# A change to a kernel

A Trainium2 kernel in raw Bass. Each change is traced through the code before it is run; then its result is given, and at the end why.

## The inputs

From the reference program:

~~~python
D_MODEL = 1024
BATCH = 1
SEQ = 512
DEPTH = 2
GRID_W = 64
CTX_LEN = 256
N_Q_HEADS = 8
N_KV_HEADS = 2
HEAD_DIM = 64
ATTN_WIDTH = N_Q_HEADS * HEAD_DIM
KV_WIDTH = N_KV_HEADS * HEAD_DIM
Q_BLOCK = 128
ROPE_THETA = 10000.0
POOL_WINDOWS = (2, 4, 8, 16)
N_POOL_GROUPS = 4
POOL_GROUP_DIM = 128
POOL_WIDTH = N_POOL_GROUPS * POOL_GROUP_DIM
MIX_IN_WIDTH = ATTN_WIDTH + 2 * KV_WIDTH + POOL_WIDTH
MIX_OUT_WIDTH = ATTN_WIDTH + POOL_WIDTH
CONV_WIDTH = D_MODEL
CONV_K = 3
N_EXPERTS = 16
EXPERT_FF = 1024
CAPACITY_FACTOR = 2
NORM_EPS = 1e-6
DEEPNORM_ALPHA = (2 * DEPTH) ** 0.25
DEEPNORM_BETA = (8 * DEPTH) ** -0.25
LRU_WIDTH = D_MODEL // 2
LRU_BLOCKS = 8
LRU_BLOCK = LRU_WIDTH // LRU_BLOCKS
CONV_WIDTH_2 = 4
LRU_C = 8.0
RET_HEADS = 8
RET_DIM = 64
RET_WIDTH = RET_HEADS * RET_DIM
RET_CHUNK = 128
RET_THETA = 10000.0
AB_IN = 2 * LRU_WIDTH + 4 * RET_WIDTH
AB_OUT = LRU_WIDTH + RET_WIDTH
NSA_HEADS = 16
NSA_KV_GROUPS = 4
NSA_HEAD_DIM = 64
CMP_LEN = 32
SLC_LEN = 64
def setup_inputs(seed=0):
    out = dict(first_inputs(seed))
    for name, value in second_inputs(seed + 1).items():
        if name != "x":
            out[name + "_2"] = value
    return out
def setup_inputs(seed=0):
    import zlib
    import numpy as np
    out = dict(_drawn_inputs(seed))
    spreads = {}
    factors = {'ctx': 8.0,
     'c_ctx': 3.017,
     'b_mod': 5.708,
     'q_norm_g': 8.0,
     'k_norm_g': 8.0,
     'pool_scale': 8.0,
     'attn_norm_2': 5.291,
     'gate_a_b_2': 8.0,
     'gate_x_b_2': 8.0,
     'cmp_pe_k_2': 64.0,
     'cmp_pe_v_2': 64.0,
     'ffn_norm_2': 5.931,
     'final_norm_2': 32.632}
    for name, (base, spread) in spreads.items():
        noise = np.random.default_rng([zlib.crc32(name.encode()), seed]).standard_normal(out[name].shape)
        drawn = base * np.exp(spread * noise) if base else spread * noise
        out[name] = __import__('jax').numpy.asarray(drawn.astype(out[name].dtype))
    for name, factor in factors.items():
        out[name] = (out[name] * factor).astype(out[name].dtype)
    return out
~~~

## The kernel

This version passes the check below. Parts that the changes do not touch are left out, as marked.

~~~python
from contextlib import ExitStack
import numpy as np
import concourse.bass as bass
from concourse import mybir
F32 = mybir.dt.float32
F32R = mybir.dt.float32r
ALU = mybir.AluOpType
ACT = mybir.ActivationFunctionType
AX = mybir.AxisListType.X
P = 128
D = 1024
S = 512
NT = S // P
NC = D // P
CTX = 256
DH = 64
E = 16
# ... lines 18 to 24 left out
HALF = 512
# ... lines 26 to 35 left out
class Lane:
# ... lines 37 to 40 left out
        self.eng, self.n, self.seen = eng, 0, {}
    def wait_ge(self, sem, value):
        if value > self.seen.get(sem.name, 0):
            self.seen[sem.name] = value
            self.eng.wait_ge(sem, value)
    def last(self):
        return self.sem, self.n
    def mark(self, *names):
        self.n += 1
        for name in names:
            self.k.note(name, self.sem, self.n)
        return self.sem, 1
    def end(self, stage):
        self.k.note(("end", stage, self.name), self.sem, self.n)
# ... lines 55 to 61 left out
    def take(self, T, job, ring=(0, 8), n=1):
        lo, hi = ring
        at = -(-self.turn.get(ring, 0) // n) * n
        self.turn[ring] = at + n
        i = lo + at % (hi - lo)
        for b in range(i, i + n):
            if self.holder[b] is not None:
                freed = self.k.every("free", *self.holder[b])
                assert freed or self.k.counting, self.holder[b]
                for sem, value in freed:
                    T.wait_ge(sem, value)
            self.holder[b] = job
        self.place[job] = (i, n)
        return self.of(job)
    def of(self, job):
        i, n = self.place[job]
        return self.ap[:, i, :] if n == 1 else self.ap[:, i:i + n, :]
class Arena:
    def __init__(self, nc, offset, words):
        self.nc, self.offset, self.words, self.at, self.made = nc, offset, words, 0, 0
    def place(self, at, shape, dtype=F32):
# ... lines 83 to 100 left out
class Ring:
# ... lines 102 to 106 left out
        self.slots = list(range(len(self.base)))
# ... lines 108 to 116 left out
        self.slots = [i for i in self.slots if i < len(self.base)]
    def load(self, Y, key, src):
        self.load_parts(Y, key, src.shape[1], src.shape[2], [(slice(0, P), slice(0, src.shape[1]), src)])
    def load_parts(self, Y, key, chunks, cols, parts):
# ... lines 121 to 131 left out
        for q, c, src in parts:
            Y.eng.dma_start(view[q, c], src).then_inc(sem, 16)
class Units:
# ... lines 135 to 143 left out
        for key, src, _ in self.plan:
# ... lines 145 to 148 left out
        key, src, take = self.plan[i]
# ... lines 150 to 154 left out
        view, hi, lo = self.views(i)
# ... lines 156 to 159 left out
        view, hi, lo = self.views(i)
        key = self.plan[i][0]
# ... lines 162 to 165 left out
    def ready(self, T, i):
        T.wait_ge(*self.k.at("unit split", self.n0 + i))
        return self.views(i)[1:]
def tt(V, out, a, b, op, *names):
    V.wait_ge(*V.last())
    V.eng.tensor_tensor(out, a, b, op).then_inc(*V.mark(*names))
def ts(V, out, a, s1, s2, op0, op1, *names):
    V.wait_ge(*V.last())
    if op1 is None:
        V.eng.tensor_scalar(out, a, s1, None, op0).then_inc(*V.mark(*names))
    else:
        V.eng.tensor_scalar(out, a, s1, s2, op0, op1).then_inc(*V.mark(*names))
def stt(V, out, a, s, b, op0, op1, *names):
    V.wait_ge(*V.last())
    V.eng.scalar_tensor_tensor(out, a, s, b, op0, op1).then_inc(*V.mark(*names))
def reduce(V, out, in_, op, *names):
    V.wait_ge(*V.last())
    V.eng.tensor_reduce(out, in_, AX, op).then_inc(*V.mark(*names))
def recip(V, out, in_, *names):
    V.wait_ge(*V.last())
    V.eng.reciprocal(out, in_).then_inc(*V.mark(*names))
def fill(V, out, value, *names):
    V.wait_ge(*V.last())
    V.eng.memset(out, value).then_inc(*V.mark(*names))
def copy(V, out, in_, *names):
    V.wait_ge(*V.last())
    V.eng.tensor_copy(out, in_).then_inc(*V.mark(*names))
def act(A, out, in_, fn, *names, **kw):
    A.wait_ge(*A.last())
    A.eng.activation(out, in_, fn, **kw).then_inc(*A.mark(*names))
def evac(lane, out, in_, *names):
    if lane.name == "act":
        act(lane, out, in_, ACT.Copy, *names)
    else:
        copy(lane, out, in_, *names)
def mm(T, out, lhsT, rhs, start, stop, *names):
    ins = T.eng.matmul(out, lhsT, rhs, start=start, stop=stop)
    if names:
        ins.then_inc(*T.mark(*names))
# ... lines 205 to 209 left out
def tr(T, k, out, in_, *names):
    n = in_.shape[0]
    ins = T.eng.transpose(out, in_, k.ident[0:n, 0:n])
    if names:
        ins.then_inc(*T.mark(*names))
# ... lines 215 to 249 left out
class Kernel:
# ... lines 251 to 257 left out
        self.T, self.V, self.A, self.G, self.Y = (
            Lane(self, n, self.sem(f"{n}_done")) for n in ("pe", "dve", "act", "pool", "sync"))
        self.psum = Psum(self, ctx.enter_context(nc.psum_tensor("psum", [P, 8, HALF], F32))[:, :, :])
# ... lines 261 to 283 left out
    def at(self, *name):
        got = self.table.get(name)
        if got is None:
            assert self.counting or name[0] == "unit used" and name[1] < 0, name
            return self.T.sem, 0
        assert len(got) == 1, name
        return got[0]
# ... lines 291 to 295 left out
    def loads(self, G, key, pairs):
        if key not in self.load_sems:
            self.load_sems[key] = self.sem(f"{key}_loaded")
        sem = self.load_sems[key]
        for out, in_ in pairs:
            G.eng.dma_start(out, in_).then_inc(sem, 16)
        self.note(("loaded", key), sem, 16 * len(pairs))
def rows(w, c0, c1, n0, n1):
# ... lines 304 to 306 left out
def long_chunk(c):
    return slice(HALF * (c // 4) + c % 4, HALF * (c // 4 + 1), 4)
# ... lines 309 to 328 left out
def feature_bank(k, T, units, i, j, x, job, last, ring=(0, 8)):
    hi, lo = units.ready(T, i)
    s = slice(j * P, (j + 1) * P)
    bank = k.psum.take(T, job, ring)
# ... lines 333 to 338 left out
    at = 0
# ... lines 340 to 344 left out
def token_pe(k, T, units, tiles, job, width, total, ring=(0, 8), between=None):
# ... lines 346 to 348 left out
        hi, lo = units.ready(T, i)
# ... lines 350 to 376 left out
    def act(self, A):
        k, m = self.k, self.mods[0]
        A.wait_ge(*k.at("cond zero"))
        A.wait_ge(*k.at("loaded", "cond"))
        for i in range(2):
            act(A, m["cond"][:, :, i], m["raw"][:, i, :], ACT.Silu, ("cond", i))
class Modulation(Nothing):
# ... lines 384 to 387 left out
        self.key = ("mod", layer)
# ... lines 389 to 396 left out
    def products(self, T, j, ring=None):
# ... lines 398 to 401 left out
        bank = k.psum.take(T, (*self.key, j), ring or self.ring)
# ... lines 403 to 407 left out
    def part(self, j):
        return self.m["part"][:, j % 2, :]
    def sums(self, T, i, ring=None):
# ... lines 411 to 413 left out
        bank = k.psum.take(T, (*self.key, "sum", i), ring or self.ring)
# ... lines 415 to 418 left out
    def part_out(self, lane, j, before=None):
# ... lines 420 to 431 left out
        bank = k.psum.of((*self.key, "sum", i)).rearrange("p (n g r) -> p n r g", n=4, g=4)
# ... lines 433 to 451 left out
class FirstModulation(Modulation):
    FIRST = 4
    BANKS, SUMS = (4, 6), (6, 8)
    def part(self, j):
        return self.parts[:, j - 2, :] if j in (2, 3) else self.m["part"][:, j % 2, :]
    def pair_pe(self, T, i):
        for j in (i, i + 2):
            self.products(T, j, self.BANKS)
        for j in (i, i + 2):
            self.sums(T, j, self.SUMS)
    def pair_dve(self, V, i):
        if i == 0:
            self.bias_dve(V)
        self.part_out(V, i + 2)
        for j in (i, i + 2):
            self.sum_out(V, j)
    def rest_pe(self, T, j):
# ... lines 469 to 476 left out
    for half in range(2):
        T.wait_ge(*k.at("diag", key))
        T.wait_ge(*k.at("ones"))
        bank = k.psum.take(T, (key, "spread", half), (0, 7))
# ... lines 481 to 483 left out
class PostNorm(Nothing):
    def __init__(self, k, key, gate_cols, gain_name, bias_name, layer):
        self.k, self.key, self.gate_cols, self.layer = k, key, gate_cols, layer
        self.names = gain_name, bias_name
        self.gain, self.bias = k.arena(D), k.arena(D)
# ... lines 489 to 504 left out
    def combine(self, V, t, half):
        k = self.k
        job = (self.key, "out", t, half)
        zb = self.z_of(t, half)
        V.wait_ge(*k.at("full", *job))
        tt(V, zb, k.psum.of(job), self.row[:, half * HALF:(half + 1) * HALF], ALU.mult, ("free", *job))
        stt(V, zb, k.h[:, t, half * HALF:(half + 1) * HALF], ALPHA, zb, ALU.mult, ALU.add)
        return zb
# ... lines 513 to 527 stand in the diff
        if t >= self.z.shape[1]:
            V.wait_ge(*k.at(self.key, "h", t - self.z.shape[1]))
        for half in range(2):
            x = self.combine(V, t, half)
            V.wait_ge(*V.last())
            V.eng.bn_stats(self.st[:, b, half, :], x).then_inc(*V.mark())
        V.wait_ge(*V.last())
        V.eng.bn_aggr(self.mv[:, b, :], self.st[:, b, :, :]).then_inc(*V.mark())
        inverse_root_a(V, self.r[:, b, :], self.mv[:, b, 1:2], 1.0, (self.key, "var", t))
    def finish(self, V, t):
        b = t % 2
        V.wait_ge(*self.k.at(self.key, "root", t))
        recip(V, self.r[:, b, :], self.r[:, b, :])
        stt(V, self.mv[:, b, 1:2], self.mv[:, b, 0:1], -1.0, self.r[:, b, :], ALU.mult, ALU.mult, (self.key, "shift", t))
    def gained(self, V, t):
        k = self.k
        V.wait_ge(*k.at(self.key, "norm", t))
        if t == 0:
            V.wait_ge(*k.at("loaded", f"{self.key}_gain"))
        if t < NT - 1:
            tt(V, self.z_of(t), self.z_of(t), self.gain, ALU.mult, (self.key, "gained", t))
# ... lines 549 to 556 stand in the diff
        A.wait_ge(*k.at(self.key, "var", t))
        act(A, self.r[:, b, :], self.r[:, b, :], ACT.Sqrt, (self.key, "root", t))
        A.wait_ge(*k.at(self.key, "shift", t))
        self.normal(A, t, self.r[:, b, :], self.mv[:, b, 1:2])
    def normal(self, A, t, scale, bias):
# ... lines 562 to 575 stand in the diff
        self.names = gain_name, bias_name
        self.gain, self.bias, self.z = memory.gain, memory.bias, memory.z
        self.st, self.mv, self.r = memory.st, memory.mv, memory.r
    def combine(self, V, t, half):
# ... lines 580 to 585 stand in the diff
            names = [("free", *job)] + ([(self.key, "norm", t)] if half else [])
            if t >= self.z.shape[1]:
                A.wait_ge(*self.k.at(self.key, "h", t - self.z.shape[1]))
            act(A, self.z_of(t, half), self.k.psum.of(job), ACT.Identity, *names, scale=scale, bias=bias)
def project_out_sync(k, Y, key, w):
    for half in range(2):
        k.ring.load(Y, (key, half), rows(w, 0, NC, half * HALF, (half + 1) * HALF))
def project_out_tile(k, T, key, xT, t):
    for half in range(2):
        T.wait_ge(*k.at("landed", (key, half)))
        w = k.ring.pieces[(key, half)]
        job = (key, "out", t, half)
        bank = k.psum.take(T, job, (0, 7))
# ... lines 599 to 603 left out
class MixerOut(Nothing):
    def __init__(self, k, key, before, m, w, xT, gain, bias, layer, heads=False):
        self.k, self.key, self.before, self.w, self.xT, self.heads = k, key, before, w, xT, heads
        self.norm = PostNorm(k, key, m["cols"][:, 16:24, 0], gain, bias, layer)
        self.next = None
    def sync(self, Y):
# ... lines 610 to 612 left out
        own = self.w[0:HALF].rearrange("(i g d) n -> i d g n", i=2, g=4)
        for half in range(2):
# ... lines 615 to 629 left out
        self.next.turn_pe(T, NT - 1)
        self.next.logits_pe(T, NT - 1)
    def act(self, A):
# ... lines 633 to 643 stand in the diff
    def dve(self, V):
        self.k.fence(V, self.before)
# ... lines 646 to 648 left out
        self.norm.norms_dve(V, lambda V: self.next.turned_out(V, NT - 2, 1))
# ... lines 650 to 662 left out
def rotate(V, x0, x1, out0, out1, cos, sin, tmp, shape, read=(), done=()):
    n, heads, half = shape
# ... lines 665 to 682 left out
class AttnInputs(Nothing):
    KEY = "attn in"
    KV, FILL, TURN, Q = (0, 3), (2, 4), (0, 2), (4, 8)
    NK = (CTX + S) // P
    PAD = 16
    def __init__(self, k, m, first, cat):
        self.k, self.m, self.first = k, m, first
# ... lines 690 to 699 left out
        self.half = k.arena.place(cat + 6 * S, (2, HALF))
        first.parts = self.inv
# ... lines 702 to 718 left out
    def pool(self, G):
# ... lines 720 to 730 left out
        G.eng.memset(self.pad, 0.0).then_inc(*G.mark(("pad zero",)))
# ... lines 732 to 796 left out
        for half in range(2):
# ... lines 798 to 835 left out
        at = 0 if what == "k" else 16 + 16 * what[1]
        return self.st[:, at:at + n]
    def root(self, A, what, n):
        s = self.stat(what, n)
        A.wait_ge(*self.k.at("mean square", what))
# ... lines 841 to 846 left out
        for half in range(2):
# ... lines 848 to 907 left out
class Attention(Nothing):
# ... lines 909 to 915 left out
        k.arena.at = inputs.heads_end
# ... lines 917 to 926 left out
    def pool(self, G):
# ... lines 928 to 933 left out
        for g in range(4):
# ... lines 935 to 941 left out
            means, own = x.dbl[:, (g + 1) % 2, 0:S], x.pad[:, g, PAD:PAD + S]
# ... lines 943 to 952 left out
        last = len(self.steps)
# ... lines 954 to 994 left out
        job = ("pt", n, i, k0)
# ... lines 996 to 1006 left out
        for job in ((n, 0, 0), (n, 0, 4), (n, 1, 0)):
            T.wait_ge(*k.at("free", "pt", *job))
        bank = k.psum.take(T, ("values", g), self.TURNED)
# ... lines 1010 to 1013 left out
    def act(self, A):
        k = self.k
        k.fence(A, AttnInputs.KEY)
        last = len(self.steps)
        for n in range(last + 3):
            if 2 <= n < last + 2:
                self.turned(A, n - 2, 0, 0)
            if n < last:
                b = n % self.BUFS
                A.wait_ge(*k.at("max", n))
                if n >= self.BUFS:
                    A.wait_ge(*k.at("full", "pt", n - self.BUFS, 1, 0))
                for i in range(2):
                    act(A, self.prob[:, b, i, :], self.score_view(n)[:, i, :], ACT.Exp,
                        *([("exp", n), ("free", "scores", n)] if i else []),
                        bias=self.neg[:, b, i:i + 1], scale=1.0, accum_out=self.sum[:, b, i:i + 1])
            if self.last_of_group(n - 3):
                g = self.steps[n - 3][0]
                A.wait_ge(*k.at("full", "values", g))
                act(A, self.m["catT"][:, g, :], k.psum.of(("values", g)), ACT.Copy, ("free", "values", g))
            if (g := self.pool_step(n - 1)) is not None:
                A.wait_ge(*k.at("full", "p out", g))
                act(A, self.m["catT"][:, 4 + g, :], k.psum.of(("p out", g)), ACT.Copy, ("free", "p out", g),
                    scale=self.p_scale[:, g:g + 1])
            if 2 <= n < last + 2:
                self.turned(A, n - 2, 1, 0)
            self.filler.step_act(A, n)
        A.end(self.KEY)
    def dve(self, V):
        k = self.k
        k.fence(V, AttnInputs.KEY)
        last = len(self.steps)
        for n in range(last + 2):
            if n < last:
                V.wait_ge(*k.at("full", "scores", n))
                V.wait_ge(*V.last())
                V.eng.tensor_reduce(self.neg[:, n % self.BUFS, :], self.score_view(n), AX, ALU.max, negate=True).then_inc(
# ... lines 1051 to 1067 left out
        job = (key, "turn", c)
        bank = k.psum.take(T, job)
# ... lines 1070 to 1074 left out
        self.k, self.m, self.before = k, m, before
# ... lines 1076 to 1084 left out
        k.arena.at = top
# ... lines 1086 to 1100 left out
    def act(self, A):
        k = self.k
        k.fence(A, self.before)
        for c in range(NC):
            A.wait_ge(*k.at("conv shifted", c))
            act(A, self.uT[0][:, c, :], self.tmp[:, c % 2, :], ACT.Copy, ("conv u hi", c))
        self.units.hi(A, 0)
        for n in range(len(self.units)):
            if n + 1 < len(self.units):
                self.units.hi(A, n + 1)
            if n % 3 == 2:
                for j in range(2):
                    i = 2 * (n // 3) + j
                    A.wait_ge(*k.at("full", "conv", "c", i))
                    if i >= 2:
                        A.wait_ge(*k.at("free", "conv", "x", i - 2))
                    act(A, self.c_sb[:, j, :], k.psum.of(("conv", "c", i)), ACT.Copy, ("free", "conv", "c", i))
        A.end(self.KEY)
# ... lines 1119 to 1149 left out
class Experts(Nothing):
    PARTS = ((0, 4), (4, 7), (7, 8))
    AHEAD = 6
    def __init__(self, k, layer, m, before):
        self.k, self.layer, self.before = k, layer, before
        self.key = ("experts", layer)
        self.end_key = f"scatter{layer}"
        cols = m["cols"]
        self.shift, self.scale, self.gate_cols = cols[:, 24:32, 0], cols[:, 32:40, 0], cols[:, 40:48, 0]
        place, at = k.arena.place, k.arena.at
        self.xeT = place(at, (NC, E * CAP))
# ... lines 1161 to 1169 left out
        self.h_parts = [place(parts + i * NT * D, (NT, D), F32R) for i in range(2)]
        self.slotsT = place(parts, (8, S), F32R)
        onehot = parts + 2 * NT * D
        self.onehot = [place(onehot + g * NT * HALF, (NT, HALF), F32R) for g in range(2)]
        self.low = [place(low, (2, D), F32R), place(onehot, (2, D), F32R), place(parts + NT * D, (4, D), F32R)]
        self.gain, self.bias, self.z = place(low, (D,)), place(low + D, (D,)), place(onehot, (4, D))
# ... lines 1176 to 1182 left out
        self.norm = SumNorm(k, self.end_key, self, "ln_ffn_g", "ln_ffn_b", layer)
    def low_of(self, pair):
        return self.low[min(pair // 2, 2)][:, pair % 2 if pair < 4 else pair - 4, :]
    def order(self):
        jobs = [(t, half) for t in range(NT) for half in range(2)]
        for e in range(E):
            yield "up", e
            if e == 0:
                yield "gates", 0
# ... lines 1192 to 1201 stand in the diff
            if 9 <= e <= 12:
# ... lines 1203 to 1214 stand in the diff
            for i in range(4):
                tr(T, k, bank[:, i * P:(i + 1) * P], k.h[:, t, long_chunk(4 * q + i)], *([("full", *job)] if i == 3 else []))
    def logits_pe(self, T, t):
        k, key = self.k, self.key
# ... lines 1219 to 1221 left out
        bank = k.psum.of((key, "logits"))
# ... lines 1223 to 1227 left out
    def turned_out(self, lane, t, q):
        k, key = self.k, self.key
        if t >= 2:
            lane.wait_ge(*k.at(key, "logits", t - 2))
        job = (key, "turn", t, q)
        lane.wait_ge(*k.at("full", *job))
        for i in range(4):
# ... lines 1235 to 1237 left out
            if lane.name == "act":
                act(lane, out, x, ACT.Identity, *names, scale=self.scale[:, c:c + 1], bias=self.shift[:, c:c + 1])
# ... lines 1240 to 1246 stand in the diff
        hi = self.h_parts[0][:, t, :]
        G.wait_ge(*k.at(key, "h hi", t))
        G.wait_ge(*G.last())
        G.eng.tensor_tensor(self.h_parts[1][:, t, :], k.h[:, t, :], hi.bitcast(F32), ALU.subtract).then_inc(
            *G.mark((key, "h split", t)))
# ... lines 1252 to 1259 left out
        for what, e in self.order():
# ... lines 1261 to 1264 left out
    def pe(self, T):
        k, key = self.k, self.key
        T.wait_ge(*k.at(key, "aff"))
        bank = k.psum.take(T, (key, "affT"))
        for t in range(NT):
            tr(T, k, bank[0:E, t * P:(t + 1) * P], self.aff[:, t, :], *([("full", key, "affT")] if t == NT - 1 else []))
        spread_pe(k, T, self.end_key, self.diag)
        T.wait_ge(*k.at(key, "ranks"))
        bank = k.psum.take(T, (key, "rank"))
# ... lines 1274 to 1283 stand in the diff
        A.wait_ge(*k.at("full", self.before, "out", NT - 1, 1))
        for c in range(NC):
            act(A, self.diag[:, c, :], k.ident, ACT.Copy, *([("diag", self.end_key)] if c == NC - 1 else []),
                scale=self.gate_cols[:, c:c + 1])
        A.wait_ge(*k.at(key, "logits less max"))
        act(A, self.aff, self.aff, ACT.Exp, (key, "exp"))
        for half in range(2):
# ... lines 1291 to 1298 stand in the diff
        A.end(self.end_key)
    def nothing(self, lane, e):
        pass
    def dve(self, V):
        k, key = self.k, self.key
# ... lines 1304 to 1316 left out
        for _ in range(CAP // 8):
            V.wait_ge(*V.last())
            V.eng.max(best, src).then_inc(*V.mark())
            V.wait_ge(*V.last())
            V.eng.match_replace(work, best, src, -1.0).then_inc(*V.mark())
            src = work
        ts(V, work, work, 0.0, None, ALU.is_lt, None)
        V.wait_ge(*k.at("loaded", f"ones{self.layer}"))
        V.wait_ge(*V.last())
        V.eng.tensor_tensor_scan(affT, self.ones[0:E, :], work, 0.0, ALU.mult, ALU.add).then_inc(*V.mark())
        tt(V, work, work, affT, ALU.mult, (key, "ranks"))
        V.wait_ge(*k.at("full", key, "rank"))
# ... lines 1329 to 1342 stand in the diff
    def pool(self, G):
        k = self.k
        G.wait_ge(*k.at(self.end_key, "back", 0, NT - 1, 1))
# ... lines 1346 to 1350 left out
    def is_slot(self, V, g, t, e0, e1):
        tt(V, self.onehot[g][:, t, e0 * CAP:e1 * CAP].rearrange("p (e j) -> p e j", j=CAP),
           self.k.slot_ids.unsqueeze(1).to_broadcast([P, e1 - e0, CAP]),
           self.rank[:, t, 8 * g + e0:8 * g + e1].unsqueeze(2).to_broadcast([P, e1 - e0, CAP]), ALU.is_equal,
           (self.key, "onehot", g, t, e0))
# ... lines 1356 to 1388 stand in the diff
        V.wait_ge(*k.at("full", *job))
        ts(V, self.xeT[:, c, g * HALF + n0:(g + 1) * HALF], k.psum.of(job)[:, n0:HALF], self.scale[:, c:c + 1],
           self.shift[:, c:c + 1], ALU.mult, ALU.add, ("free", *job))
    def gather_pe(self, T, c):
        job = (self.key, "gather", 1, c)
        bank = self.k.psum.take(T, job)
# ... lines 1395 to 1397 left out
    def gates_pe(self, T, g):
        k, key = self.k, self.key
        bank = k.psum.take(T, (key, "gates", g))
        for pr in range(4):
            pair = 4 * g + pr
            for t in range(NT):
                T.wait_ge(*k.at(key, "onehot", g, t, 0 if g or pr == 0 else 2))
# ... lines 1405 to 1407 left out
    def gates_dve(self, V, g):
        k, key = self.k, self.key
        V.wait_ge(*k.at("full", key, "gates", g))
        copy(V, self.slot_gate[:, 8 * g:8 * g + 8], k.psum.of((key, "gates", g))[:, 0:8], ("free", key, "gates", g))
    def slots_pe(self, T, t):
        k, key = self.k, self.key
        for g in range(2):
            T.wait_ge(*k.at("free", key, "gather", 1, NC - 1))
# ... lines 1416 to 1420 left out
    def slots_out(self, lane, t, g):
        k = self.k
        job = (self.key, "slots", t, g)
        lane.wait_ge(*k.at("full", *job))
        evac(lane, self.slotsT[:, 4 * g:4 * g + 4, t * P:(t + 1) * P], k.psum.of(job).rearrange("p (a b) -> p a b", a=4),
             ("free", *job))
    def slots_act(self, A, t):
        self.slots_out(A, t, 0)
    def slots_dve(self, V, t):
# ... lines 1430 to 1438 stand in the diff
            for c in range(NC):
                piece = (key, w, e, c // 4)
                T.wait_ge(*k.at("landed", piece))
                x = self.xeT[:, c, e * CAP:(e + 1) * CAP]
# ... lines 1443 to 1450 left out
    def up_act(self, A, e):
        k, key = self.k, self.key
# ... lines 1453 to 1456 left out
    def up_dve(self, V, e):
        k, key, b = self.k, self.key, e % 2
# ... lines 1459 to 1465 left out
        k, key, b = self.k, self.key, e % 2
        T.wait_ge(*k.at(key, "hidden", e))
        bank = k.psum.take(T, (key, "hid", e))
# ... lines 1469 to 1472 left out
        k, key, b = self.k, self.key, e % 2
        T.wait_ge(*k.at("free", key, "hid", e))
        bank = k.psum.take(T, (key, "down", e))
# ... lines 1476 to 1487 left out
    def y_parts(self, e):
        q, pair = slice(64 * (e % 2), 64 * (e % 2) + 64), e // 2
        hi = self.high[q, :, pair * P:(pair + 1) * P]
        lo, y = [x.rearrange("p (c n) -> p c n", c=NC) for x in (self.low_of(pair)[q, :], self.y[q, :])]
        return hi, lo, y, self.slot_gate[q, e:e + 1]
    def flip_act(self, A, e):
        k, key = self.k, self.key
        A.wait_ge(*k.at("full", key, "hid", e))
        if e >= 2:
            A.wait_ge(*k.at("full", key, "down", e - 2))
# ... lines 1498 to 1500 left out
    def down_act(self, A, e):
        k, key = self.k, self.key
        hi, lo, y, gate = self.y_parts(e)
        A.wait_ge(*k.at("free", key, "down", e))
        act(A, hi, y, ACT.Copy, (key, "y hi", e), scale=gate)
    def down_dve(self, V, e):
        k, key = self.k, self.key
        q = slice(64 * (e % 2), 64 * (e % 2) + 64)
        V.wait_ge(*k.at("full", key, "down", e))
        for half in range(2):
# ... lines 1511 to 1514 left out
        hi, lo, y, gate = self.y_parts(e)
        V.wait_ge(*k.at(key, "y hi", e))
        stt(V, lo, y, gate, hi.bitcast(F32), ALU.mult, ALU.subtract, (key, "y split", e))
    def back_pe(self, T, job):
        k = self.k
        i, t, half = job
        p0, p1 = self.PARTS[i]
        T.wait_ge(*k.at(self.key, "y split", 2 * p1 - 1))
        T.wait_ge(*k.at("free", self.key, "slots", t, 0))
        T.wait_ge(*k.at("free", self.key, "slots", t, 1))
        last = i == len(self.PARTS) - 1
# ... lines 1526 to 1528 left out
        bank = k.psum.of(name) if last else k.psum.take(T, name)
        for pair in range(p0, p1):
# ... lines 1531 to 1534 left out
    def plus_pe(self, T, job):
        k = self.k
        t, half = job
        T.wait_ge(*k.at(self.end_key, "back", 1, t, half))
        bank = k.psum.take(T, (self.end_key, "out", t, half))
# ... lines 1540 to 1542 left out
        i, t, half = job
# ... lines 1544 to 1552 left out
class Normed(Nothing):
    def __init__(self, k, key, gain_cols, dst, before):
        self.k, self.key, self.gain_cols, self.dst, self.before = k, key, gain_cols, dst, before
        mark = k.arena.at
        self.scaled, self.r, self.gain = k.arena(NT, D), k.arena(NT), k.arena(NC)
        k.arena.at = mark
# ... lines 1559 to 1567 left out
    def act(self, A):
        k = self.k
        k.fence(A, self.before)
        rms_act(k, A, self.key, self.scaled, self.r)
        A.wait_ge(*k.at("loaded", f"{self.key}_gain"))
        for c in range(NC):
            A.wait_ge(*k.at("full", self.key, "turn", c))
            act(A, self.dst[0][:, c, :], k.psum.of((self.key, "turn", c)), ACT.Copy, (self.key, "hi", c), scale=self.gain[:, c:c + 1])
        A.end(self.key)
# ... lines 1577 to 1599 left out
    def __init__(self, k, key, before, w, xT, pairs=False):
# ... lines 1601 to 1625 left out
    def act(self, A):
        self.k.fence(A, self.before)
        A.end(self.key)
    def pool(self, G):
        G.end(self.key)
class Swiglu(Nothing):
    GROUP = 12
    def __init__(self, k, layer, before):
        d = k.dram
        self.k, self.key = k, f"ffn{layer}"
        mark = k.arena.at
# ... lines 1637 to 1642 left out
        for f0 in range(0, NF, self.GROUP):
            f1 = min(f0 + self.GROUP, NF)
            plans = [column_units((name, layer), w, f0 * P, f1 * P) for name, w in (("w1", w1), ("w3", w3))]
            up = Units(k, [u for two in zip(*plans) for u in two])
            down = [Units(k, chunk_units(("w2", layer, half), w2, f0, f1, half * HALF, (half + 1) * HALF)) for half in range(2)]
# ... lines 1648 to 1674 left out
    def act(self, A):
        k = self.k
        self.norm.act(A)
        k.fence(A, self.norm.key)
        todo = self.all_units()
        self.next_hi(A, todo)
        before = None
        for f0, f1, up, down in self.groups:
            for n in range(len(up)):
                self.next_hi(A, todo)
                if n % 2:
                    for b in range(2):
                        self.gate_act(A, f0, n, b, before)
            for half in range(2):
                for i in range(len(down[half])):
                    self.next_hi(A, todo)
            before = (self.key, "out", f0, 1, NT - 1)
        A.end(self.key)
# ... lines 1693 to 1735 left out
    def gate_dve(self, V, f0, n, b, before):
        k = self.k
        gate, up = self.up_job(f0, n - 1, b), self.up_job(f0, n, b)
        j = f0 + n // 2 * 2 + b
        V.wait_ge(*k.at("free", *gate))
        V.wait_ge(*k.at("full", *up))
# ... lines 1742 to 1758 left out
class Recurrent(Nothing):
# ... lines 1760 to 1762 left out
    FILL, O, TURNED = (0, 2), (2, 3), (3, 4)
# ... lines 1764 to 1948 left out
    def act(self, A):
# ... lines 1950 to 1952 left out
        for phase in range(-2, 12):
# ... lines 1954 to 1969 left out
            if phase in (3, 4):
                for j in (2 * phase - 6, 2 * phase - 5):
                    for what, gb, dst in (("r", self.ga_b, self.r), ("i", self.gx_b, self.i)):
                        A.wait_ge(*k.at("full", "lru", what, j))
# ... lines 1974 to 2020 left out
    def dve(self, V):
# ... lines 2022 to 2025 left out
        for phase in range(-2, 12):
# ... lines 2027 to 2052 left out
            if phase == 6:
                for j in range(4):
# ... lines 2055 to 2059 left out
                    V.eng.tensor_tensor_scan(i, self.a[:, j, :], u, 0.0, ALU.mult, ALU.add).then_inc(*V.mark())
# ... lines 2061 to 2151 left out
class SparseInputs(Nothing):
    KEY = "nsa in"
    BUFS = 8
    def __init__(self, k, before):
# ... lines 2156 to 2179 left out
        first = dict(q0=0, q1=512, s=1536, w=2048, g=2560)
# ... lines 2181 to 2255 left out
    def compress_down_pe(self, T, i):
        k = self.k
        T.wait_ge(*k.at("free", "cmp up", i))
# ... lines 2259 to 2273 left out
    def act(self, A):
        k = self.k
        self.norm.act(A)
        k.fence(A, self.norm.key)
        u = self.units
        for i in range(2):
            u["cmp"].hi(A, i)
        u["q0"].hi(A, 0)
        for j in (0, 2):
            self.cmp_copy(A, j)
        u["q0"].hi(A, 1)
        u["q1"].hi(A, 0)
        self.copies(A, "q0")
        u["q1"].hi(A, 1)
        for i in range(2):
            A.wait_ge(*k.at("full", "cmp up", i))
            A.wait_ge(*k.at("free", "cmp pe", i))
            A.wait_ge(*k.at("nsa g zero"))
            act(A, self.g_sb[:, i, 0:2 * N_CMP], k.psum.of(("cmp up", i))[:, 0:2 * N_CMP], ACT.Gelu_apprx_tanh, ("free", "cmp up", i),
                bias=self.bias[:, i:i + 1])
        u["s"].hi(A, 0)
        self.copies(A, "q1")
        u["s"].hi(A, 1)
        self.turned_act(A, "q0")
        u["w"].hi(A, 0)
        self.copies(A, "s")
        u["w"].hi(A, 1)
        self.turned_act(A, "q1")
        u["g"].hi(A, 0)
        self.copies(A, "w")
        u["g"].hi(A, 1)
        for t in range(NT):
            A.wait_ge(*k.at("full", "nsa", "g", t))
            act(A, self.gates[:, t, :], k.psum.of(("nsa", "g", t))[:, 0:48], ACT.Sigmoid, ("free", "nsa", "g", t))
        A.end(self.KEY)
# ... lines 2309 to 2379 left out
    def compress_dve(self, V, i):
        k = self.k
        places = [(slice(32 * j, 32 * j + N_CMP), self.vc[:, j, :]) for j in range(4)] if i else [(slice(0, N_CMP), self.cmp_tm)]
        for p in range(2):
            V.wait_ge(*k.at("full", "cmp down", i, p))
# ... lines 2385 to 2392 left out
class SparseAttention(Nothing):
# ... lines 2394 to 2415 left out
    def first(self, n):
        t, a, branch, r, _ = self.units[n]
        return branch == 1 and r == 0
    def last(self, n):
        t, a, branch, r, heads = self.units[n]
        return branch == 2 and r + heads == 4
# ... lines 2422 to 2539 left out
    def act(self, A):
        k = self.k
        k.fence(A, SparseInputs.KEY)
        last = len(self.units)
        for n in range(last + 4):
            if n >= 4 and self.last(n - 4):
                self.values_out(A, *self.units[n - 4][:2])
            if n < last:
                self.exps(A, n)
            if 2 <= n < last + 2:
                self.turned(A, n - 2, 0)
        A.end(self.KEY)
    def exps(self, A, n):
# ... lines 2553 to 2564 left out
        for p in range(2):
            for h in range(heads):
                m = p * heads + h
                act(A, pr[:, m, :], sc[:, p, h, :], ACT.Exp,
                    *([("nsa exp", n), ("free", "nsa s", n)] if m == 2 * heads - 1 else []),
                    bias=self.neg[:, b, m:m + 1], scale=1.0, accum_out=self.sum[:, b, m:m + 1])
# ... lines 2571 to 2585 left out
    def maxima(self, V, n):
# ... lines 2587 to 2591 left out
        if branch == 0:
# ... lines 2593 to 2598 left out
            V.eng.tensor_reduce(neg, sc, AX, ALU.max).then_inc(*V.mark())
# ... lines 2600 to 2606 left out
        V.eng.tensor_reduce(neg, sc, AX, ALU.max, negate=True).then_inc(*V.mark(("nsa max", n)))
    def normalise(self, V, n):
# ... lines 2609 to 2612 left out
        gates = self.x.gates[:, t, :].rearrange("p (a g r b) -> p b g a r", a=2, g=2, b=3)[:, branch]
# ... lines 2614 to 2631 left out
class Final(Nothing):
# ... lines 2633 to 2639 left out
    def act(self, A):
        self.k.fence(A, self.before)
        rms_act(self.k, A, self.KEY, self.scaled, self.r)
# ... lines 2643 to 2649 left out
    def sync(self, Y):
        k = self.k
        for t in range(NT):
            Y.wait_ge(*k.at("result", t))
            Y.eng.dma_start(self.out[0, t * P:(t + 1) * P, :], self.scaled[:, t, :]).then_inc(k.out_landed, 16)
        Y.wait_ge(k.out_landed, 16 * NT)
def plan(k, out):
# ... lines 2657 to 2668 left out
    first = FirstModulation(k, 0, m0, AttnInputs.FILL)
# ... lines 2670 to 2766 left out
~~~

## The check

Each version is built for the chip and then run in the instruction-level simulator with its race detector on. The run must end, and the outputs must be finite and agree with the reference within bounds. A version can fail by a data race, a semaphore race, a deadlock, NaN or inf, wrong values, a read of memory that it has not written, or a refusal by the build. The simulator fills memory that was never written with NaN and refuses most reads of bytes that still belong to an earlier tile. The race detector takes semaphore waits and drains, with what follows from them, as order. Queue order serves between TensorE's matmuls and transposes, except in the row-tile case below; on another engine it does not order a compute instruction's write after an earlier compute instruction's read, whatever the distance. It also counts as data races, when nothing orders them, two engines on one PSUM bank and 32-partition quadrant, reads included; two matmuls from different row tiles of one tiling mode into one bank and quadrant; and two Pool instructions in which different Q7 cores both read or both write the same 16 partitions, the cores being counted from each operand's start partition. A wait on an engine's compute instruction covers its earlier compute instructions. Most reads of SBUF or PSUM bytes last written under another tensor's name are refused, padding included.

## Change 1, to the kernel above

~~~diff
--- before.py
+++ after.py
@@ -513,15 +513,13 @@
     def z_of(self, t, half=None):
         z = self.z[:, t % self.z.shape[1], :]
         return z if half is None else z[:, half * HALF:(half + 1) * HALF]
-    def norms_dve(self, V, between=None):
+    def norms_dve(self, V, between):
         for t in range(NT):
             self.stats(V, t)
-            if t:
-                self.gained(V, t - 1)
             self.finish(V, t)
-        if between:
-            between(V)
-        self.gained(V, NT - 1)
+            if t == NT - 1:
+                between(V)
+            self.gained(V, t)
     def stats(self, V, t):
         k = self.k
         b = t % 2
@@ -549,8 +547,8 @@
             return
         for half in range(2):
             n = slice(half * HALF, (half + 1) * HALF)
-            tt(V, self.z_of(t, half), self.z_of(t, half), self.gain[:, n], ALU.mult, *([] if half else [(self.key, "gained", t)]))
-        tt(V, k.h[:, t, n], self.z_of(t, 1), self.bias[:, n], ALU.add, (self.key, "h rest"))
+            tt(V, self.z_of(t, half), self.z_of(t, half), self.gain[:, n], ALU.mult)
+            tt(V, k.h[:, t, n], self.z_of(t, half), self.bias[:, n], ALU.add, *([(self.key, "h", t)] if half else []))
     def norm_act(self, A, t):
         k = self.k
         b = t % 2
@@ -562,14 +560,10 @@
         act(A, self.z_of(t), self.z_of(t), ACT.Identity, (self.key, "norm", t), scale=scale, bias=bias)
     def norm_pool(self, G, t):
         k = self.k
-        n = slice(0, D if t < NT - 1 else HALF)
-        G.wait_ge(*k.at(self.key, "gained", t))
-        G.wait_ge(*G.last())
-        G.eng.tensor_tensor(k.h[:, t, n], self.z_of(t)[:, n], self.bias[:, n], ALU.add).then_inc(*G.mark((self.key, "h", t)))
-def h_ready(k, lane, key, t):
-    lane.wait_ge(*k.at(key, "h", t))
-    if t == NT - 1:
-        lane.wait_ge(*k.at(key, "h rest"))
+        if t < NT - 1:
+            G.wait_ge(*k.at(self.key, "gained", t))
+            G.wait_ge(*G.last())
+            G.eng.tensor_tensor(k.h[:, t, :], self.z_of(t), self.bias, ALU.add).then_inc(*G.mark((self.key, "h", t)))
 class SumNorm(PostNorm):
     def __init__(self, k, key, memory, gain_name, bias_name, layer):
         self.k, self.key, self.layer = k, key, layer
@@ -580,6 +574,13 @@
         job = (self.key, "out", t, half)
         V.wait_ge(*self.k.at("full", *job))
         return self.k.psum.of(job)
+    def norms_dve(self, V):
+        for t in range(NT):
+            self.stats(V, t)
+            self.finish(V, t)
+            if t:
+                self.gained(V, t - 1)
+        self.gained(V, NT - 1)
     def normal(self, A, t, scale, bias):
         for half in range(2):
             job = (self.key, "out", t, half)
@@ -633,11 +634,14 @@
         self.k.fence(A, self.before)
         self.norm.spread(A, 0)
         for t in range(NT):
-            self.norm.norm_act(A, t)
+            if t == NT - 1:
+                self.norm.norm_act(A, t)
             if t:
                 self.next.split_act(A, t - 1)
                 for q in range(2 if t < NT - 1 else 1):
                     self.next.turned_out(A, t - 1, q)
+            if t < NT - 1:
+                self.norm.norm_act(A, t)
         A.end(self.key)
         self.next.turned_out(A, NT - 1, 0)
         self.next.split_act(A, NT - 1)
@@ -1192,10 +1196,12 @@
             if e == 5:
                 yield from (("slots", t) for t in range(NT))
                 yield "gates", 1
+            if e == 0:
+                yield "pair", 1
             if e:
                 yield "down", e - 1
-            if e < 2:
-                yield from (("rest", c) for c in range(4 * e, 4 * e + 4))
+            if e in (1, 2):
+                yield from (("rest", c) for c in range(4 * e - 4, 4 * e))
             if 2 <= e <= 4:
                 yield from (("gather", c) for c in range(3 * e - 6, min(3 * e - 3, NC)))
             yield "flip", e
@@ -1203,12 +1209,12 @@
                 yield from (("back", (0, *j)) for j in jobs[2 * (e - 9):2 * (e - 8)])
             if e in (14, 15):
                 yield from (("back", (1, *j)) for j in jobs[4 * (e - 14):4 * (e - 13)])
+        yield "down", E - 1
         yield from (("plus", j) for j in jobs[:self.AHEAD])
-        yield "down", E - 1
         yield from (("back", (2, *j)) for j in jobs)
     def turn_pe(self, T, t):
         k, key = self.k, self.key
-        h_ready(k, T, self.before, t)
+        T.wait_ge(*k.at(self.before, "h", t))
         for q in range(2):
             job = (key, "turn", t, q)
             bank = k.psum.take(T, job, (0, 7))
@@ -1240,7 +1246,7 @@
             else:
                 ts(lane, out, x, self.scale[:, c:c + 1], self.shift[:, c:c + 1], ALU.mult, ALU.add, *names)
     def split_act(self, A, t):
-        h_ready(self.k, A, self.before, t)
+        A.wait_ge(*self.k.at(self.before, "h", t))
         act(A, self.h_parts[0][:, t, :], self.k.h[:, t, :], ACT.Copy, (self.key, "h hi", t))
     def pool_row(self, G, t):
         k, key = self.k, self.key
@@ -1274,10 +1280,10 @@
         for t in range(NT):
             tr(T, k, bank[:, t * E:(t + 1) * E], self.work[0:E, t * P:(t + 1) * P],
                *([("full", key, "rank")] if t == NT - 1 else []))
-        self.first_pe(T)
+        self.pair_pe(T, 0)
         for what, e in self.order():
             {"slots": self.slots_pe, "up": self.up_pe, "down": self.down_pe, "gates": self.gates_pe, "flip": self.flip_pe,
-             "rest": self.rest_pe, "gather": self.gather_pe, "plus": self.plus_pe, "back": self.back_pe}[what](T, e)
+             "pair": self.pair_pe, "rest": self.rest_pe, "gather": self.gather_pe, "plus": self.plus_pe, "back": self.back_pe}[what](T, e)
         T.end(self.end_key)
     def act(self, A):
         k, key = self.k, self.key
@@ -1291,8 +1297,9 @@
             A.wait_ge(*k.at("full", self.end_key, "spread", half))
             act(A, self.row[:, half * HALF:(half + 1) * HALF], k.psum.of((self.end_key, "spread", half)), ACT.Copy,
                 ("free", self.end_key, "spread", half))
+        self.pair_act(A, 0)
         for what, e in self.order():
-            {"slots": self.slots_act, "up": self.up_act, "flip": self.flip_act}.get(what, self.nothing)(A, e)
+            {"slots": self.slots_act, "up": self.up_act, "flip": self.flip_act, "pair": self.pair_act}.get(what, self.nothing)(A, e)
         self.down_act(A, E - 1)
         for t in range(NT):
             self.norm.norm_act(A, t)
@@ -1329,14 +1336,13 @@
         copy(V, self.rank, k.psum.of((key, "rank"))[:, 0:NT * E].rearrange("p (t e) -> p t e", e=E), ("free", key, "rank"))
         for t in range(NT):
             self.is_slot(V, 0, t, 0, 2)
-        for q in range(2):
-            self.first_dve(V, q)
+        self.pair_dve(V, 0)
         for t in range(NT):
             self.is_slot(V, 0, t, 2, E // 2)
         for t in range(NT):
             self.is_slot(V, 1, t, 0, E // 2)
         for what, e in self.order():
-            {"slots": self.slots_dve, "up": self.up_dve, "down": self.down_dve, "gates": self.gates_dve, "rest": self.rest_dve,
+            {"slots": self.slots_dve, "up": self.up_dve, "down": self.down_dve, "gates": self.gates_dve, "pair": self.pair_dve, "rest": self.rest_dve,
              "gather": self.gather_dve, "back": self.back_dve}.get(what, self.nothing)(V, e)
         self.norm.norms_dve(V)
         V.end(self.end_key)
@@ -1356,33 +1362,61 @@
     def gather(self, T, out, c, g, e0, e1, *names):
         k, key = self.k, self.key
         for t in range(NT):
-            T.wait_ge(*k.at(key, "onehot", g, t, e0))
+            T.wait_ge(*k.at(key, "onehot", g, t, 0 if g else 2))
             T.wait_ge(*k.at(key, "h hi", t))
             T.wait_ge(*k.at(key, "h split", t))
             for i, part in enumerate(self.h_parts):
                 end = t == NT - 1 and i == 1
                 mm(T, out, part[:, t, long_chunk(c)], self.onehot[g][:, t, e0 * CAP:e1 * CAP], t == 0 and i == 0, end,
                    *(names if end else []))
-    def first_pe(self, T):
+    def pair_pe(self, T, p):
+        k, key = self.k, self.key
+        own = slice(p * P, (p + 1) * P)
+        for half in range(2):
+            job = (key, "rows", p, half)
+            bank = k.psum.take(T, job)
+            for t in range(NT):
+                T.wait_ge(*k.at(key, "onehot", 0, t, 2 if p else 0))
+                T.wait_ge(*k.at(key, "h hi", t))
+                T.wait_ge(*k.at(key, "h split", t))
+                for i, part in enumerate(self.h_parts):
+                    end = t == NT - 1 and i == 1
+                    mm(T, bank, self.onehot[0][:, t, own], part[:, t, half * HALF:(half + 1) * HALF], t == 0 and i == 0, end,
+                       *([("full", *job)] if end else []))
+        for half in range(2):
+            T.wait_ge(*k.at("free", key, "rows", p, half))
         for q in range(2):
-            job = (self.key, "first", q)
-            bank = self.k.psum.take(T, job)
+            job = (key, "pair", p, q)
+            bank = k.psum.take(T, job)
             for i in range(4):
-                self.gather(T, bank[:, i * P:(i + 1) * P], 4 * q + i, 0, 0, 2, *([("full", *job)] if i == 3 else []))
-    def first_dve(self, V, q):
-        k = self.k
-        job = (self.key, "first", q)
+                tr(T, k, bank[:, i * P:(i + 1) * P], self.y[:, long_chunk(4 * q + i)], *([("full", *job)] if i == 3 else []))
+    def rows_out(self, lane, p, half):
+        job = (self.key, "rows", p, half)
+        lane.wait_ge(*self.k.at("full", *job))
+        evac(lane, self.y[:, half * HALF:(half + 1) * HALF], self.k.psum.of(job), ("free", *job))
+    def pair_act(self, A, p):
+        k = self.k
+        self.rows_out(A, p, 0)
+        job = (self.key, "pair", p, 0)
+        A.wait_ge(*k.at("full", *job))
+        for c in range(4):
+            act(A, self.xeT[:, c, p * P:(p + 1) * P], k.psum.of(job)[:, c * P:(c + 1) * P], ACT.Identity,
+                *([("free", *job)] if c == 3 else []), scale=self.scale[:, c:c + 1], bias=self.shift[:, c:c + 1])
+    def pair_dve(self, V, p):
+        k = self.k
+        self.rows_out(V, p, 1)
+        job = (self.key, "pair", p, 1)
         V.wait_ge(*k.at("full", *job))
         for i in range(4):
-            c = 4 * q + i
-            ts(V, self.xeT[:, c, 0:P], k.psum.of(job)[:, i * P:(i + 1) * P], self.scale[:, c:c + 1],
+            c = 4 + i
+            ts(V, self.xeT[:, c, p * P:(p + 1) * P], k.psum.of(job)[:, i * P:(i + 1) * P], self.scale[:, c:c + 1],
                self.shift[:, c:c + 1], ALU.mult, ALU.add, *([("free", *job)] if i == 3 else []))
     def rest_pe(self, T, c):
         job = (self.key, "gather", 0, c)
         bank = self.k.psum.take(T, job)
-        self.gather(T, bank[:, P:HALF], c, 0, 2, E // 2, ("full", *job))
+        self.gather(T, bank[:, 2 * P:HALF], c, 0, 4, E // 2, ("full", *job))
     def rest_dve(self, V, c):
-        self.gathered(V, 0, c, P)
+        self.gathered(V, 0, c, 2 * P)
     def gathered(self, V, g, c, n0):
         k = self.k
         job = (self.key, "gather", g, c)
@@ -1430,9 +1464,9 @@
         self.slots_out(V, t, 1)
     def up_pe(self, T, e):
         k, key = self.k, self.key
-        for q in (range(2) if e == 0 else ()):
-            T.wait_ge(*k.at("free", key, "first", q))
-        for c in (range(NC) if e in (2, 8) else ()):
+        for q in (range(2) if e in (0, 2) else ()):
+            T.wait_ge(*k.at("free", key, "pair", e // 2, q))
+        for c in (range(NC) if e in (4, 8) else ()):
             T.wait_ge(*k.at("free", key, "gather", e // 8, c))
         for w in ("w_exp_gate", "w_exp_up"):
             bank = k.psum.take(T, (key, w, e))
~~~

### Trace

1. The diff, hunk by hunk.
   - `PostNorm.norms_dve`: order is stats, finish, `between` at t=3, gained(t).
   - `gained`: for t=3 DVE writes both halves of `k.h` and notes "h",3.
   - `norm_pool`: only t<3. `h_ready` is gone.
   - `SumNorm.norms_dve`: stats, finish, gained(t-1).
   - `MixerOut.act`: `norm_act(t)` comes after the turn of t-1, except at t=3.
   - `order`: "pair",1 at e=0, rest at e=1,2, down 15 before plus.
   - `turn_pe`, `split_act`: one wait each.
   - Dispatch tables: pair on PE, ACT, DVE.
   - `gather`: onehot wait name. `first_*` becomes `pair_*` through `self.y`; rest covers columns 256:512.
   - `up_pe`: waits at e=0,2 (pair) and 4,8 (gather).

2. PostNorm loop. Can the ACT order deadlock with DVE? t=0: DVE stats(0) gives "var"; ACT `norm_act(0)` gives "root"; DVE finish gives "shift"; ACT gives "norm"; DVE gained(0); Pool "h",0. ACT loop 1 first does split(0) and turned_out(0), which need h 0 and PE's turn 0. Neither needs `norm_act(1)`. DVE is then in stats(1) or waiting for "root",1, which ACT reaches after turned_out(0). t=2 is alike. At t=3 ACT does `norm_act(3)` first, DVE finish(3), then `between` waits for turn 2 half 1. That needs h 2, from gained(2) before stats(3). PE's exact interleave is left out, but each turn t waits for h t, which no longer depends on a later tile. No cycle shows.

3. "h",3. Is it noted once? `*([(self.key, "h", t)] if half else [])` notes it on DVE's last add, and Pool skips t=3, so `at` sees one entry. Who read `k.h[:,3]` before DVE overwrites columns 0:512? In the scatter stage ACT's "h hi" and Pool's "h split" are waited by PE in `pair_pe`, and DVE waits on later PE work. In the mixer DVE fences on the stage before and already wrote columns 512:1024. The later Pool read in the row split waits on "h hi", and `split_act` waited on h. Closed.

4. r and mv slots, b=t%2. stats(2) overwrites slot 0, which ACT's normal(0) read. In both orders gained(0), which waits "norm",0, precedes stats(2). SumNorm: iteration 1 ends with gained(0). Closed.

5. `pair_pe(0)` operands. lhsT is `onehot[0][:, t, 0:128]`, rhs `part[:, t, half*512:+512]`, both F32R; out is [128,512] fp32, one bank, 8 matmuls with start on the first. Rows are slots. The transpose reads `self.y[:, long_chunk(c)]`, 128 columns of step 4, giving features by slots, the same feature set the old lhsT used. ACT writes chunks c=0..3, DVE c=4..7, columns p*128:+128, experts 2p and 2p+1. Rest writes 256:512 from one-hot columns 4*64:8*64 into `bank[:, 2 * P:HALF]`. Columns 0:512 are covered exactly. `is_slot` notes e0 0 and 2 for g=0 and 0 for g=1, matching `0 if g else 2`.

6. Does a missing order hit `y`? ACT writes columns 0:512 and DVE 512:1024; PE waits "free" of both rows jobs before transposing. Pair 1 rewrites y after "full" of rows 1, PE instructions after pair 0's transposes, and a wait covers the earlier ones; PSUM writes of PE finish in order by the Trainium skill's TensorE page. `down_dve(0)` waits "full" down 0, after pair 1 in order; PE had waited for ACT's rows write, so that write is ordered too. Where `y` is placed is left out. The old first write was at down 0, with h_parts, both onehots and xeT still live, so it overlaps none of those. An overlap with something read until gates 0, rank for example, cannot be seen.

7. ACT's new writes into xeT. `up_pe(0)` waits free pair 0 q 0 and 1, e=2 waits pair 1, e=4 waits rest. Expert 1 uses pair 0, expert 3 pair 1. Earlier users of those bytes on DVE and Pool are behind PE's waits for onehot and "h split". PSUM: rows and pair jobs take separate banks, each read by one lane. Activation with per-partition scale and bias from PSUM is legal, and so is a DVE copy from PSUM.

8. Bank ring of 8 around the new order. From e=1: down 0 at x, rest x+1..x+4, hid 1 at x+5, whose earlier holder is hid 0, freed. From e=2: up 2 at x-2,x-1, down 1 at x, rest x+1..x+4, gather x+5..x+7, hid 2 at x+8, the bank of down 1. Could this close a cycle if ACT makes "y hi",1 only after hid 2? `down_act` waits "free" down 1 and only then makes "y hi"; DVE waits "y hi" after that release. So "free" down 1 does not need hid 2. x+5..x+7 hold hid 1 and the two up 2 banks, freed before. No cycle.
   e=0: rows, pair, up 0, gates, rows, pair, hid 0: rows 1 half 1 lands on rows 0's bank, already freed.

9. Tail. e=15 takes up, up, down 14, hid, four backs: 8. Down 15 gets up 15's gate bank, needed free before "hidden"; plus jobs take the next. `down_dve(15)` waits PE down 15, now issued earlier. DVE's back jobs precede it in both streams. Plus 7 falls on down 15's bank, freed by DVE. The rest of `back_pe` keeps its order.

10. Lifetime of onehot[0]: rest reads it until e=2 and slots at e=5, ahead of down 4; `low[1]` on the same bytes is first written by down 4, at e=5, after PE's down 4. h_parts were read until e=4 anyway. Closed.

11. Weighing. The riskiest new access is the reuse of `y` by two writers, closed by `T.wait_ge(*k.at("free", key, "rows", p, half))` and by the later "full" down 0. What stays open is y's placement and the unprinted PE order in the mixer. The forecast is that the version passes.

Verdict before the run: it passes the check (chance of passing: 84 in 100).

### Result

The version passed the check. It also gave the right result on a Trainium2 chip.

## Why change 1 passed

A near version deadlocked:

~~~text
DeadlockException: Deadlock detected!
simulate(): machine quiescent with 41 timeline(s) still parked — deadlock:
  core 0 I-12792: parked on SemWait { wait: SyncWait { sync_type: semaphore, id: 102, ant_name: Some("act_done"), wait_mode: sem_ge_imm, wait_value: Some(148), wait_reg: None }, receive_overhead_ns: 11 }
  core 0 I-16859: parked on SemWait { wait: SyncWait { sync_type: semaphore, id: 103, ant_name: Some("pool_done"), wait_mode: sem_ge_imm, wait_value: Some(20), wait_reg: None }, receive_overhead_ns: 4 }
[cut]
~~~

From that version to this one:

~~~diff
--- before.py
+++ after.py
@@ -514,13 +514,11 @@
         z = self.z[:, t % self.z.shape[1], :]
         return z if half is None else z[:, half * HALF:(half + 1) * HALF]
-    def norms_dve(self, V, between=None):
+    def norms_dve(self, V, between):
         for t in range(NT):
             self.stats(V, t)
             self.finish(V, t)
-            if t:
-                self.gained(V, t - 1)
-        if between:
-            between(V)
-        self.gained(V, NT - 1)
+            if t == NT - 1:
+                between(V)
+            self.gained(V, t)
     def stats(self, V, t):
         k = self.k
@@ -577,4 +575,11 @@
         V.wait_ge(*self.k.at("full", *job))
         return self.k.psum.of(job)
+    def norms_dve(self, V):
+        for t in range(NT):
+            self.stats(V, t)
+            self.finish(V, t)
+            if t:
+                self.gained(V, t - 1)
+        self.gained(V, NT - 1)
     def normal(self, A, t, scale, bias):
         for half in range(2):
~~~

The easiest place to break is the mixer's loop. `MixerOut.act` now runs `split_act(A, t - 1)` before `norm_act(A, t)` for t = 1 and 2. Tile t-1 of `h` must therefore be complete without anything from `norm_act(A, t)`.

The line that keeps this right is `self.gained(V, t)`, placed straight after `self.finish(V, t)`. From ACT, `gained(0)` needs only "norm" 0, which ACT gives in its first trip; its other wait is for the gain's load. Pool then adds the bias and marks "h" 0. At t = 3 ACT runs `norm_act` first, and `between(V)` waits for the logits of tile 0 and a turn of tile 2, whose `gained(2)` came before `stats(3)`.

The near version had `self.gained(V, t - 1)` after `self.finish(V, t)`. DVE in `finish(1)` waits for "root" 1. ACT makes it in `norm_act(1)`, behind `split_act(0)`, which waits for "h" 0. Pool makes "h" 0 after "gained" 0, and DVE issues that only after `finish(1)`. The cycle closes at t = 1.

The parked waits on `act_done` at 148 and `pool_done` at 20 are likely "root" 1 and "h" 0; the message names neither. `SumNorm` keeps the late `gained` safely, because its ACT loop calls `norm_act` for all tiles in a row. The deciding rule comes from the code: each engine's instructions wait in program order.

The trace in hindsight. The forecast was right. Step 2 decided it: it ran "norm" 0, `gained(0)`, Pool's "h" 0, then ACT's second trip, and found that neither wait needs `norm_act(1)`; that is the cycle in which the near version stopped. Step 11 ranked the reuse of `y` as the riskiest access, while the near run failed in the norm loop. Steps 2, 6 and 9 rested partly on left-out lines: the mixer's PE order, the placement of `y`, and the bodies of the back jobs. The passing run settles these doubts for the check, and the chip's right result supports the same.

To carry over. When one engine's work on tile t-1 is moved ahead of its step for tile t, follow each wait of the moved work through the other engines and confirm that none of them first needs that step for tile t. Check each caller's loop order separately where they share a helper.
